# A change to a kernel

A Trainium2 kernel in Tile. Each change is traced through the code before it is run; then its result is given, and at the end why.

## The inputs

From the reference program:

~~~python
D_MODEL = 2048
BATCH = 1
SEQ = 256
DEPTH = 1
GLA_HEADS = 4
GLA_VAL = D_MODEL // 2
GLA_DV = GLA_VAL // GLA_HEADS
GLA_DK = GLA_DV // 2
GLA_KEY = GLA_HEADS * GLA_DK
GLA_LR = 16
GLA_TAU = 16.0
GLA_CHUNK = 64
RW_HEAD = 64
RW_WIDTH = D_MODEL // 2
RW_HEADS = RW_WIDTH // RW_HEAD
RW_W_LR = 64
RW_A_LR = 64
RW_G_LR = 128
RW_DECAY_SCALE = 0.606531
RW_LN_EPS = 64e-5
N_EXPERTS = 16
CAPACITY = 2
D_FF_EXPERT = D_MODEL // 2
DEEPNORM_ALPHA = (2 * DEPTH) ** 0.25
DEEPNORM_BETA = (8 * DEPTH) ** -0.25
LN_EPS = 1e-5
GLA_SPLITS = (GLA_KEY, GLA_KEY, GLA_VAL, GLA_VAL, GLA_LR, GLA_LR)
RW_SPLITS = (RW_WIDTH, RW_WIDTH, RW_WIDTH, RW_W_LR, RW_W_LR, RW_A_LR, RW_G_LR)
GLA_COLS = sum(GLA_SPLITS)
RW_COLS = sum(RW_SPLITS)
N_IN_COLS = GLA_COLS + RW_COLS + 2 * D_MODEL
kernel_name = 'hybrid_gla_rwkv7_ecmoe_deepnorm'
~~~

The reference program's inputs, by name, type and shape:

~~~text
x: float32 [1, 256, 2048]
w_in: float32 [1, 2048, 10592]
gla_a_up_f: float32 [1, 16, 512]
gla_a_bias_f: float32 [1, 512]
gla_a_up_b: float32 [1, 16, 512]
gla_a_bias_b: float32 [1, 512]
gla_norm_g: float32 [1, 1024]
rw_mu: float32 [1, 3392]
rw_w0_f: float32 [1, 1024]
rw_w_up_f: float32 [1, 64, 1024]
rw_w0_b: float32 [1, 1024]
rw_w_up_b: float32 [1, 64, 1024]
rw_a0: float32 [1, 1024]
rw_a_up: float32 [1, 64, 1024]
rw_g_up: float32 [1, 128, 1024]
rw_k_k: float32 [1, 1024]
rw_k_a: float32 [1, 1024]
rw_r_k: float32 [1, 16, 64]
rw_ln_g: float32 [1, 1024]
rw_ln_b: float32 [1, 1024]
w_up_gla: float32 [1, 1024, 2048]
w_up_rwkv: float32 [1, 1024, 2048]
w_out: float32 [1, 2048, 2048]
ln1_g: float32 [1, 2048]
ln1_b: float32 [1, 2048]
w_router: float32 [1, 2048, 16]
w1: float32 [1, 16, 2048, 1024]
w3: float32 [1, 16, 2048, 1024]
w2: float32 [1, 16, 1024, 2048]
ln2_g: float32 [1, 2048]
ln2_b: float32 [1, 2048]
~~~

## The kernel

This version passes the check below. Parts that the changes do not touch are left out, as marked.

~~~python
from contextlib import ExitStack
import concourse.bass as bass
import concourse.tile as tile
from concourse import mybir
import concourse._compat as _compat
def _warn_once_fixed(msg, *args, **kwargs):
    kwargs.pop("level", None)
_compat.warn_once_per_call_stack = _warn_once_fixed
_compat.log.warn_once_per_call_stack = _warn_once_fixed
try:
    import concourse.bass as _b
    _b.log.warn_once_per_call_stack = _warn_once_fixed
except Exception:
    pass
F32 = mybir.dt.float32
F32R = mybir.dt.float32r
I32 = mybir.dt.int32
U32 = mybir.dt.uint32
U8 = mybir.dt.uint8
AF = mybir.ActivationFunctionType
OP = mybir.AluOpType
AX = mybir.AxisListType
PSUM = bass.MemoryType.PSUM
DRAM = bass.MemoryType.DRAM
D = 2048
T = 256
KB = D // 128
HG, DK, DV = 4, 128, 256
NP = 8
DECAY = 0.606531
E, F, CAP = 16, 1024, 32
ALPHA = 2.0 ** 0.25
SCALE_Q = 128.0 ** -0.5
GQ, GK, GV, GG, GAF = 0, 512, 1024, 2048, 3072
RW = 3104
RR, RK, RV, RX = RW, RW + 1024, RW + 2048, RW + 3072
GATE_GLA, GATE_RW = 6496, 8544
PROWS = [
    ("mu", 0, 27), ("w0_f", 27, 8), ("w0_b", 35, 8), ("a0", 43, 8), ("k_k", 51, 8), ("k_a", 59, 8),
    ("r_k", 67, 8), ("ln_g", 75, 8), ("ln_b", 83, 8), ("bias_f", 91, 4), ("bias_b", 95, 4), ("norm_g", 99, 8),
]
POFF = {n: o for n, o, _ in PROWS}
def build(tc, x, w_in, gla_a_up_f, gla_a_bias_f, gla_a_up_b, gla_a_bias_b, gla_norm_g,
          rw_mu, rw_w0_f, rw_w_up_f, rw_w0_b, rw_w_up_b, rw_a0, rw_a_up, rw_g_up,
          rw_k_k, rw_k_a, rw_r_k, rw_ln_g, rw_ln_b, w_up_gla, w_up_rwkv, w_out,
          ln1_g, ln1_b, w_router, w1, w3, w2, ln2_g, ln2_b, out, dbg=None, stop=None):
    nc = tc.nc
    dbg = dbg or {}
    st = ExitStack()
    mm, act, dve, pool = nc.tensor.matmul, nc.scalar.activation, nc.vector, nc.gpsimd
    def tt(out_, a, b, op):
        dve.tensor_tensor(out_, a, b, op=op)
    def dump(name, ap):
        if name in dbg:
            nc.sync.dma_start(dbg[name], ap)
    nc.scalar.preload_act_table_set("natural_log_exp_and_others")
    const = st.enter_context(tc.tile_pool(name="const", bufs=1, side="left"))
    psum = st.enter_context(tc.tile_pool(name="psum", bufs=1, space=PSUM))
    dram = st.enter_context(tc.tile_pool(name="scratch", bufs=2, space=DRAM))
    def bank(tag):
        return psum.tile([128, 512], F32, tag=tag, name=tag, bufs=4)
    mid = st.enter_context(tc.tile_pool(name="mid", bufs=1, side="left"))
    phase_a, chain_pool = ExitStack(), ExitStack()
    sp = phase_a.enter_context(tc.tile_pool(name="pa", bufs=1, side="right"))
    cp = chain_pool.enter_context(tc.tile_pool(name="pc", bufs=1, side="left"))
    main_tags = {"wraw", "whi", "wlo", "shd", "am", "t2"}
    def S(shape, tag, bufs=1, dt=F32):
        return (mid if tag in ("t8", "t8b", "x16") else sp if tag in main_tags else cp).tile(shape, dt, tag=tag, name=tag, bufs=bufs)
    NRA, NRX, NRT, NRP, NRB = 9, 4, 2, 3, 7
    first = ["a"] * NRA + ["x"] * NRX + ["t"] * NRT + ["p"] * NRP + ["b"] * (NRB - 1)
    use = ["a"] * NRA + ["t"] * NRT + ["p"] * NRP + ["b"] * (NRB - 1) + ["x"] * NRX
    again = ["a"] * NRA + ["t"] * NRT + ["b"] * NRB
    ring_a, ring_b, ring_p, issued, taken, pair = [], [], [], {}, [0], []
    order = []
    def down_cols(gq):
        return [(0, D)] if gq < 3 else [(0, 1024), (1024, 512), (1536, 256), (1792, 128), (1920, 128)]
    def down_rows(n):
        return min(4, D // n)
    for gq in range(E // 4):
        for e in range(4 * gq, 4 * gq + 4):
            for u in range(D // 256):
                order += [wap[0, e, u * 256:u * 256 + 256, :].rearrange("(p k) f -> p k f", k=2) for wap in (w1, w3)]
        for c0, n in down_cols(gq):
            nf = down_rows(n)
            for f0 in range(0, F, nf * 128):
                order += [w2[0, e, f0:f0 + nf * 128, c0:c0 + n].rearrange("(k p) f -> p k f", p=128)
                          for e in range(4 * gq, 4 * gq + 4)]
    def prefetch(halves=False):
        i = len(issued)
        if i < len(first):
            slot = first[i]
            i = use.index(slot) + first[:i].count(slot)
        else:
            slot = again[(i - len(first)) % len(again)]
        ap = order[i]
        shape = list(ap.shape)
        if slot == "a":
            t = ring_a[0].tile(shape, F32, tag="ring_a", name="ring_a", bufs=NRA)
        elif slot == "x":
            if not pair:
                both = S([128, 2, 2048], "x16", 2)
                pair.extend((both[:, 0], both[:, 1]))
            t = pair.pop(0).rearrange("p (k f) -> p k f", k=shape[1])
        elif slot == "t":
            t = S(shape, "t8b", 2)
        elif slot == "p":
            t = ring_p[0].tile(shape, F32, tag="ring_p", name="ring_p", bufs=NRP)
        else:
            t = ring_b[0](shape)
        issued[i] = t
        if not halves:
            nc.sync.dma_start(t, ap)
            return None
        n = shape[1] // 2
        nc.sync.dma_start(t[:, 0:n], ap[:, 0:n])
        return lambda: nc.sync.dma_start(t[:, n:], ap[:, n:])
    def take():
        while taken[0] not in issued:
            prefetch()
        taken[0] += 1
        return issued[taken[0] - 1]
    def C(shape, name, dt=F32):
        return const.tile(shape, dt, tag=name, name=name)
    ident = C([128, 128], "ident")
    ones_blk = S([128, 128], "ones_blk")
    ones_dv = S([128, 128], "ones_dv")
    pool.memset(ident, 1.0)
    pool.affine_select(ident, ident, pattern=[[-1, 128]], compare_op=OP.is_equal, fill=0.0, base=0, channel_multiplier=1)
    def ccol(name, val):
        t = C([128, 1], name)
        dve.memset(t, val)
        return t
# ... lines 133 to 137 left out
    dve.memset(prow, 0.0)
    def rows(o, n, ap):
        nc.scalar.dma_start(prow[o:o + n, :], ap.rearrange("(a b) -> a b", b=128))
    region = ExitStack()
    region.enter_context(tc.manual_schedule())
    xt_hi = S([128, KB, T], "x16", 2, dt=F32R)
    xt_lo = S([128, KB, T], "x16", 2, dt=F32R)
    load = nc.sync.dma_start
    xr = {}
    for half in range(2):
        for t2 in range(2):
            xr[t2 * 2 + half] = S([128, 1024], *(("t4", 3) if half else ("t8b", 2)))
    def load_x(q):
        for t2 in range(2):
            load(xr[t2 * 2 + q // 2][:, q % 2 * 512:q % 2 * 512 + 512], x[0, t2 * 128:t2 * 128 + 128, q * 512:q * 512 + 512])
    load_x(0)
    def P(n, i):
        return prm[:, POFF[n] + i:POFF[n] + i + 1]
# ... lines 156 to 159 left out
    KU, RAWB, AHEAD, CB = 2, 3, 6, 9
# ... lines 161 to 163 left out
    W = w_in[0]
    def job(name, kind, loads, ncols, ops, evac, K=D):
        j = dict(name=name, kind=kind, loads=loads, ncols=ncols, ops=ops, evac=evac, nk=K // 128, raw={}, w={})
        jobs.append(j)
        flat_u.extend((j, u) for u in range(K // (128 * KU)))
        flat_k.extend((j, k) for k in range(K // 128))
    ptr = dict(u=0, k=0)
    early, pace = [], [0.0]
    EARLY_UP, EARLY_OUT = 0.02, 0.65
    def fetch():
# ... lines 174 to 177 left out
        raw = S([128, KU, j["ncols"]], "wraw", RAWB)
        for c0, n, ap in j["loads"]:
            load(raw[:, :, c0:c0 + n], ap[u * KU * 128:(u + 1) * KU * 128, :].rearrange("(k p) f -> p k f", p=128))
        j["raw"][u] = raw
        pace[0] += EARLY_OUT if j["ops"] is out_ops else EARLY_UP
        while early and pace[0] >= 1.0:
            pace[0] -= 1.0
            rest = early.pop(0)()
            if callable(rest):
                early.insert(0, rest)
        pace[0] = min(pace[0], 1.0)
    def split():
        if ptr["k"] >= len(flat_k):
# ... lines 191 to 194 left out
        lo = S([128, j["ncols"]], "wlo", CB, dt=F32R)
        act(hi, raw, AF.Copy)
        tt(lo, raw, hi, OP.subtract)
        j["w"][k] = (hi, lo)
        ptr["k"] += 1
# ... lines 200 to 203 left out
    def drain():
        if evacs:
            n, g = evacs[0]
            try:
                next(g)
            except StopIteration:
                evacs.pop(0)
                done.add(n)
    def stream():
        for _ in range(AHEAD):
            split()
        for j in jobs:
# ... lines 216 to 221 left out
            for k in range(nk):
# ... lines 223 to 225 left out
                if j["kind"] == "t":
                    for cb in range(nb):
                        o = banks[cb // 2][:, (cb % 2) * 256:(cb % 2) * 256 + 256]
                        sl = slice(cb * 128, cb * 128 + 128)
                        mm(o, whi[:, sl], hi(k), start=(st0 and cb % 2 == 0), stop=False, skip_group_check=True)
                        mm(o, whi[:, sl], lo(k), start=False, stop=False, skip_group_check=True)
                        mm(o, wlo[:, sl], hi(k), start=False, stop=st1, skip_group_check=True)
                        if cb < nb - 1:
                            yield 0.32
                else:
                    for t2 in range(2):
                        sl = slice(t2 * 128, t2 * 128 + 128)
                        o = banks[t2][:, 0:j["ncols"]]
                        mm(o, hi(k)[:, sl], whi, start=st0, stop=False)
                        mm(o, hi(k)[:, sl], wlo, start=False, stop=False)
                        mm(o, lo(k)[:, sl], whi, start=False, stop=st1)
                        if t2 == 0:
                            yield 0.00125 * j["ncols"]
                drain()
                yield 0.00125 * j["ncols"] if j["kind"] == "m" else 0.32
            evacs.append((j["name"], j["evac"](banks)))
    filler = stream()
    credit = [0.0]
    def pump(us):
        credit[0] += us
        while credit[0] > 0:
            w = next(filler, None)
            if w is None:
                credit[0] = 0.0
                drain()
                return
            credit[0] -= w
    def need(*names):
        while not all(n in done for n in names):
            if next(filler, None) is None:
                assert evacs
                drain()
    def run_chain(g):
        for w in g:
            pump(w)
    def cols(c, n):
        return W[:, c:c + n]
    def ops_x():
        return (lambda k: xt_hi[:, k, :]), (lambda k: xt_lo[:, k, :])
    def shift(src, nb, mb, dst, slot):
        pp = ppad[:, 2 * slot:2 * slot + nb]
        act(pp[:, :, 1:257], src.rearrange("p (a t) -> p a t", t=T)[:, 0:nb, :], AF.Copy)
        yield
        for b in range(nb):
            sm = S([128, T], "shs", 2)
            tt(sm, pp[:, b, 0:256], pp[:, b, 2:258], OP.add)
            act(dst[:, b], pp[:, b, 1:257], AF.Identity, scale=mu1[:, mb + b:mb + b + 1])
            dve.scalar_tensor_tensor(dst[:, b], sm, muh[:, mb + b:mb + b + 1], dst[:, b], op0=OP.mult, op1=OP.add)
            yield
    def cap(e):
        dve.tensor_scalar(e, e, 3e38, None, op0=OP.min)
    def sigm(e):
        act(e, e, AF.Ln, bias=c_one)
        act(e, e, AF.Exp, scale=-1.0)
    lx = S([128, 3, T], "lx")
# ... lines 286 to 294 left out
        act(sg, sg, AF.Exp, scale=-1.0)
# ... lines 296 to 305 left out
    spill = dram.tile([3, 1024, T], F32, tag="spill", name="spill", bufs=1)
    y_dram = [dram.tile([1024, T], F32, tag=f"yd{i}", name=f"yd{i}", bufs=1) for i in range(2)]
    gq_dram = dram.tile([2, 512, T], F32, tag="gqk", name="gqk", bufs=1)
    gv_dram = dram.tile([T, 1024], F32, tag="gvd", name="gvd", bufs=1)
    gg_dram = dram.tile([1024, T], F32, tag="ggd", name="ggd", bufs=1)
    gate_dram = dram.tile([8, 128, 1024], F32, tag="gate", name="gate", bufs=1)
    def rw_jobs():
# ... lines 313 to 315 left out
        for i in range(0, 12, 2):
            pair = blocks[i:i + 2]
            def ev(banks, pair=pair):
                for s, (g, n) in enumerate(pair):
                    t = S([128, 2, T], "shd", 2)
                    yield from shift(banks[s], 2, mu0[n] + 2 * g, t, s)
                    load(spill[n, g * 256:g * 256 + 256, :].rearrange("(a p) t -> p a t", p=128), t)
                    done.add(f"rw{g}{n}")
            if i == 2:
                job("lora", "t", [(0, 192, cols(RX, 192)), (192, 64, cols(GAF, 64)), (256, 128, cols(RX + 192, 128))], 384, ops_x, ev_lora)
            job(f"rw{i}", "t", [(s * 256, 256, cols(base[n] + g * 256, 256)) for s, (g, n) in enumerate(pair)], 512, ops_x, ev)
    def gla_jobs():
        for n, (c, sc) in enumerate(((GQ, SCALE_Q), (GK, 1.0))):
            def ev(b, n=n, sc=sc):
                for i in range(2):
                    t = S([128, 2, T], "shd", 2)
                    act(t, b[i].rearrange("p (a t) -> p a t", a=2), AF.Copy, scale=sc)
                    load(gq_dram[n, i * 256:i * 256 + 256, :].rearrange("(a p) t -> p a t", p=128), t)
                    yield
            job(f"gqk{n}", "t", [(0, 512, cols(c, 512))], 512, ops_x, ev)
        for s in range(2):
            def ev(b, s=s):
                for t2 in range(2):
                    t = S([128, 512], "shd", 2)
                    act(t, b[t2], AF.Copy)
                    load(gv_dram[t2 * 128:t2 * 128 + 128, s * 512:s * 512 + 512], t)
                    yield
            job(f"gv{s}", "m", [(0, 512, cols(GV + s * 512, 512))], 512, ops_x, ev)
        for s in range(2):
            def ev(b, s=s):
                for i in range(4):
# ... lines 347 to 358 left out
                    if i % 2:
                        c0 = s * 512 + i // 2 * 256
                        load(gg_dram[c0:c0 + 256, :].rearrange("(a p) t -> p a t", p=128), t)
            job(f"gg{s}", "t", [(0, 512, cols(GG + s * 512, 512))], 512, ops_x, ev)
    def gate_jobs():
        for s in range(8):
            def ev(b, s=s):
                for t2 in range(2):
                    ge = S([128, 512], "shd", 2)
                    act(ge, b[t2], AF.Exp, scale=-1.0)
                    yield
                    cap(ge)
                    yield
                    sigm(ge)
                    yield
                    load(gate_dram[s, :, t2 * 512:t2 * 512 + 512], ge)
# ... lines 375 to 378 left out
    def up_jobs(n, wap, first):
        for s in range(4):
            def ops(s=s):
                if ybox[n] is None:
                    return None
                yh = ybox[n]
                if (n, s) not in gates:
                    gates[n, s] = S([128, 2, 512], "t8b", 2)
                    load(gates[n, s].rearrange("p a f -> p (a f)"), gate_dram[n * 4 + s])
                return (lambda k: yh[:, 0, k, :]), (lambda k: yh[:, 1, k, :])
# ... lines 389 to 403 left out
    def out_ops():
        if mt_box[0] is None:
            return None
        return (lambda k: mt_box[0][:, k, :]), (lambda k: mt_box[1][k // 2][:, k % 2, :])
# ... lines 408 to 410 left out
    def out_jobs():
        stripes = [(0, 512), (512, 512), (1024, 512), (1536, 256), (1792, 256)]
        for s, (c0, n) in enumerate(stripes):
            def ev(b, s=s, c0=c0, n=n):
                if s == 0:
                    lbox.append(bank("ax")[:, 0:32].rearrange("p (a e) -> p a e", a=2))
                for t2 in range(2):
                    o = z[t2][:, c0:c0 + n]
                    dve.scalar_tensor_tensor(o, o, ALPHA, b[t2][:, 0:n], op0=OP.mult, op1=OP.add)
                    yield
                for t2 in range(2):
                    for c in range(c0, c0 + n, 256):
                        dve.bn_stats(bst[t2][:, c // 256, :], z[t2][:, c:c + 256])
                for kb0 in range(c0 // 128, (c0 + n) // 128, 2):
                    pss = [bank("ax") for _ in range(2)]
                    for t2 in range(2):
                        for j in range(2):
                            nc.tensor.transpose(pss[t2][:, j * 128:j * 128 + 128], z[t2][:, kb0 * 128 + j:kb0 * 128 + 256:2], ident)
                    yield
                    zts = []
                    for t2 in range(2):
                        zts.append(S([128, 2, 128], "shd", 2))
                        act(zts[t2], pss[t2][:, 0:256].rearrange("p (a t) -> p a t", a=2), AF.Copy)
                    yield
                    for t2 in range(2):
                        for j in range(2):
                            kb = kb0 + j
                            mm(lbox[0][:, t2, :], zts[t2][:, j, :], wr[:, kb, :], start=(kb + t2 == 0),
                               stop=(kb == KB - 1), skip_group_check=True)
                    yield
            job(f"out{s}", "m", [(0, n, w_out[0][:, c0:c0 + n])], n, out_ops, ev)
    rw_jobs()
    gla_jobs()
    gate_jobs()
    up_jobs(1, w_up_rwkv[0], True)
    up_jobs(0, w_up_gla[0], False)
    out_jobs()
    fetch()
# ... lines 449 to 464 left out
        ps = bank("ax")
# ... lines 466 to 477 left out
    ps = bank("ax")
# ... lines 479 to 523 left out
        ps = bank("ax")
# ... lines 525 to 536 left out
        ps = bank("ax")
# ... lines 538 to 568 left out
        pool.tensor_scalar(id2, ident, 2.0, None, op0=OP.mult)
    state = [{} for _ in range(5)]
    def v4(t):
        return t.rearrange("p a (c t) -> p a c t", c=4)
    def lw_load(g):
        lw = S([128, 3, 256], "lw", 2)
        gc = slice(g * 256, g * 256 + 256)
        load(lw[0:64, 0, :], rw_w_up_f[0][:, gc])
        load(lw[64:128, 0, :], rw_w_up_b[0][:, gc])
        load(lw[0:64, 1, :], rw_a_up[0][:, gc])
        load(lw[:, 2, :], rw_g_up[0][:, gc])
        return lw
    def rwkv_load(g):
        need(*[f"rw{g}{n}" for n in range(3)])
        t = []
        for n in range(3):
            t.append(S([128, 2, T], "ld", 3))
            load(t[n], spill[n, g * 256:g * 256 + 256, :].rearrange("(a p) t -> p a t", p=128))
        return t
# ... lines 588 to 600 left out
        ps = bank("ax")
# ... lines 602 to 626 left out
        act(a_, a_, AF.Ln, bias=c_one)
# ... lines 628 to 635 left out
        act(sq, sq, AF.Exp, scale=-0.5)
        act(a_, a_, AF.Exp, scale=-1.0)
# ... lines 638 to 672 left out
    def rwkv_group(g, st, ahead, before):
# ... lines 674 to 678 left out
        ps = bank("ax")
        for t2 in range(2):
# ... lines 681 to 688 left out
        sc1 = dram.tile([65536], F32, tag="sc1", name="sc1")
# ... lines 690 to 715 left out
        sc2 = dram.tile([65536], F32, tag="sc2", name="sc2")
# ... lines 717 to 747 left out
        ps = bank("ax")
# ... lines 749 to 764 left out
        for t in range(2, 16, 2):
            J = t + 1
# ... lines 767 to 789 left out
        ps = bank("ax")
# ... lines 791 to 796 left out
        ps = bank("ax")
# ... lines 798 to 807 left out
        ps = bank("ax")
# ... lines 809 to 814 left out
        c1 = S([128, 16, 32], "t2", T2B)
# ... lines 816 to 828 left out
        ps = bank("ax")
# ... lines 830 to 847 left out
        def small():
            ps = bank("ax")
            return ps[:, 0:256].rearrange("q (d p f) -> q d p f", d=2, p=2)
# ... lines 851 to 912 left out
    def rwkv_post(g, st):
# ... lines 914 to 927 left out
        yield 1.01
        act(var, var, AF.Ln, scale=1.0 / 64, bias=c_epsr)
        act(var, var, AF.Exp, scale=-0.5)
        pg = bank("ax")
# ... lines 932 to 936 left out
        ps = bank("ax")
        for p in range(2):
            for c in range(4):
                for h in range(2):
                    sl = slice(64 * h, 64 * h + 64)
                    mm(ps[sl, p * T + c * 64:p * T + c * 64 + 64], yt[sl, c, p, :], ident[sl, sl], start=True, stop=True)
        yo = S([128, 2, T], "t2", T2B)
        for p in range(2):
            act(yo[:, p, :], ps[:, p * T:p * T + T], AF.Identity, bias=P("ln_b", p0 + p), scale=P("ln_g", p0 + p))
        tt(yo, yo, bv, OP.add)
        tt(yo, pg.rearrange("p (a t) -> p a t", a=2), yo, OP.mult)
# ... lines 948 to 950 left out
    def gla_load(hp):
        need("gqk0", "gqk1", f"gv{hp}", f"gg{hp}")
        h0 = 2 * hp
        lw = S([128, 3, 256], "lw", 2)
        pool.memset(lw[64:96, 0:2, :], 0.0)
        load(lw[64:80, 0, :], gla_a_up_f[0][:, h0 * 128:h0 * 128 + 256])
        load(lw[80:96, 1, :], gla_a_up_b[0][:, h0 * 128:h0 * 128 + 256])
        q_, k_ = [S([128, 2, T], "ld", 3) for _ in range(2)]
        for n, t in enumerate((q_, k_)):
            load(t, gq_dram[n, h0 * 128:h0 * 128 + 256, :].rearrange("(a p) t -> p a t", p=128))
        return q_, k_, lw
    def gla_pair(hp, ld, ahead, side):
# ... lines 963 to 965 left out
        rst_g = S([128, 512], "ud")
        pool.memset(rst_g, 1.0)
        pool.memset(rst_g.rearrange("p (a b) -> p a b", b=128)[:, :, 0:1], 0.0)
        cums = S([128, 2, 2, T], "av")
        for d, nm in enumerate(("bias_f", "bias_b")):
            ps = bank("ax")
            mn = S([128, 2, T], "t2", T2B)
# ... lines 973 to 975 left out
            for h in range(2):
                o = ps[:, h * T:h * T + T]
                act(ab[:, h, :], o, AF.Abs, bias=P(nm, h0 + h))
                dve.tensor_scalar(mn[:, h, :], o, P(nm, h0 + h), 0.0, op0=OP.add, op1=OP.min)
            yield 5.86
            act(ab, ab, AF.Exp, scale=-1.0)
            act(ab, ab, AF.Ln, bias=c_one)
            yield 0.76
            tt(mn, mn, ab, OP.subtract)
            cs = cums[:, d]
            dve.tensor_tensor_scan(cs.rearrange("p a t -> p (a t)"), rst_g, mn.rearrange("p a t -> p (a t)"), 0.0,
                                   op0=OP.mult, op1=OP.add)
            lg.append((mn, cs))
            yield 0.69
        v_tm = S([128, 2, 512], "t4", 3)
# ... lines 991 to 994 left out
        Bx = S([128, 2, T], "t2", T2B)
        tt(Bx, lg[1][1], lg[1][0], OP.subtract)
        att = S([128, 2, 2, T], "t4", 3)
        ps = bank("ax")
# ... lines 999 to 1005 left out
        IT = 1.0 / 16.0
        def bl(t, s):
            return t.rearrange("p a t -> p (a t)").rearrange("p (b u) -> p b u", u=2 * s)
        def sums(s):
            DFt, DBt = [S([128, 2, T], "t2p", 4) for _ in range(2)]
            if s == 128:
                tt(DFt[:, :, 0:128], Fc[:, :, 127:128].broadcast_to([128, 2, 128]), Fc[:, :, 0:128], OP.subtract)
                tt(DBt[:, :, 0:128], lg[1][1][:, :, 127:128].broadcast_to([128, 2, 128]), Bx[:, :, 0:128], OP.subtract)
            else:
                n = 512 // (2 * s)
                tt(bl(DFt, s), bl(Fc, s), bl(Fc, s)[:, :, s - 1:s].broadcast_to([128, n, 2 * s]), OP.subtract)
                tt(bl(DBt, s), bl(Bx, s), bl(Bx, s)[:, :, s:s + 1].broadcast_to([128, n, 2 * s]), OP.subtract)
            return DFt, DBt
        def exps(s, DFt, DBt):
# ... lines 1020 to 1031 left out
        def scale(qe, ke):
            tt(ke, ke, k_, OP.mult)
            tt(qe, qe, q_, OP.mult)
            return qe, ke
# ... lines 1036 to 1039 left out
        ex = [exps(levels[0], *df.pop(0))]
        df.append(sums(levels[2]))
        yield 1.30
        sc = [scale(*ex.pop(0))]
        ex.append(exps(levels[1], *df.pop(0)))
        yield 1.94
        for li, s in enumerate(levels):
            qe, ke = sc.pop(0)
            if li + 1 < len(levels):
                sc.append(scale(*ex.pop(0)))
            if li + 2 < len(levels):
                ex.append(exps(levels[li + 2], *df.pop(0)))
            if li + 3 < len(levels):
                df.append(sums(levels[li + 3]))
            yield 1.22
            ps = bank("ax")
# ... lines 1056 to 1061 left out
            for j in range(2):
                if s == 128:
                    act(att[:, :, j, (1 - j) * 128:(1 - j) * 128 + 128], pv[:, :, j, :], AF.Copy)
                else:
                    dve.copy_predicated(att[:, :, j, j * 128:j * 128 + 128],
# ... lines 1067 to 1071 left out
        for h in range(2):
# ... lines 1073 to 1078 left out
            act(osq, po, AF.Square)
            pos.append((po, osq))
        yield 0.52
        for h in range(2):
            po, osq = pos[h]
            pr = bank("ax")
            for vh in range(2):
                mm(pr[:, 0:T], ones_dv, osq[:, vh * T:vh * T + T], start=(vh == 0), stop=(vh == 1))
            rs = S([128, T], "t2", T2B)
            act(rs, pr[:, 0:T], AF.Ln, bias=c_eps)
            act(rs, rs, AF.Exp, scale=-0.5)
            yield 0.70
            yg = S([128, 2, T], "t2", T2B)
            for vh in range(2):
                cb = (h0 + h) * 2 + vh
                dve.scalar_tensor_tensor(yg[:, vh, :], po[:, vh * T:vh * T + T], P("norm_g", cb), rs, op0=OP.mult, op1=OP.mult)
            cb = (h0 + h) * 2
            tt(yg, yg, gs[:, 2 * h:2 * h + 2, :], OP.mult)
# ... lines 1097 to 1100 left out
    def load_y(n, tag, bufs):
        yr = S([128, NP, T], "t8", 2)
        load(yr, y_dram[n].rearrange("(a p) t -> p a t", p=128))
        yield 13.60
        yh = S([128, 2, NP, T], tag, bufs, dt=F32R)
        for q in range(4):
            sl = slice(2 * q, 2 * q + 2)
            act(yh[:, 0, sl], yr[:, sl], AF.Copy)
            tt(yh[:, 1, sl], yr[:, sl], yh[:, 0, sl], OP.subtract)
            yield 0.77
        ybox[n] = yh
    def merge_t():
        mt_hi = S([128, KB, T], "am", 1, dt=F32R)
        for s in range(4):
# ... lines 1115 to 1120 left out
            for kq in range(2 * s, 2 * s + 2):
                ps = bank("ax")
                for j in range(2):
                    kb = kq * 2 + j
                    for t2 in range(2):
                        nc.tensor.transpose(ps[:, j * 256 + t2 * 128:j * 256 + t2 * 128 + 128],
                                            merged[:, t2, kb * 128:kb * 128 + 128], ident)
                hi = mt_hi[:, kq * 2:kq * 2 + 2, :]
                pv = ps.rearrange("p (a t) -> p a t", a=2)
                act(hi, pv, AF.Copy)
                mt_lo = S([128, 2, T], "t2", T2B, dt=F32R)
                tt(mt_lo, pv, hi, OP.subtract)
                mt_box[1].append(mt_lo)
                yield 0.05
            if s == 0:
                for t2 in range(2):
                    z.append(S([128, D], "t8", 2))
                    load(z[t2], x[0, t2 * 128:t2 * 128 + 128, :])
    pump(2.00)
    run_chain(setup())
    need("lora")
    def all_chains():
# ... lines 1143 to 1158 left out
        def ahead(g):
            def f():
                if g < 4:
                    return beside(rwkv_prep(g, rwkv_load(g), state[g]))
                state[4]["ld"] = gla_load(0)
                return lambda us: 0.0
            return f
# ... lines 1166 to 1169 left out
        before = beside(iter(()))
# ... lines 1171 to 1178 left out
        ring_a.append(st.enter_context(tc.tile_pool(name="ra", bufs=1, side="left", reuse_waits="tile")))
        early.extend([lambda: prefetch(True)] * NRA)
        yield from load_y(0, "x16", 2)
        yield from merge_t()
    run_chain(all_chains())
    early.extend([lambda: prefetch(True)] * (NRX + NRT))
    need("out4")
    while early:
        rest = early.pop(0)()
        if callable(rest):
            rest()
    mv = C([128, 2, 2], "mv1")
    rs = C([128, 2, 2], "rs1")
    def ln_stats(bs, mv, rs):
        for t2 in range(2):
            dve.bn_aggr(mv[:, t2, :], bs[t2].rearrange("p a f -> p (a f)"))
        act(rs[:, :, 0:1], mv[:, :, 1:2], AF.Ln, bias=c_eps)
        act(rs[:, :, 0:1], rs[:, :, 0:1], AF.Exp, scale=-0.5)
    ln_stats(bst, mv, rs)
    dve.scalar_tensor_tensor(rs[:, :, 1:2], mv[:, :, 0:1], -1.0, rs[:, :, 0:1], op0=OP.mult, op1=OP.mult)
    af_ = C([128, 2, 16], "aff")
    for t2 in range(2):
        dve.scalar_tensor_tensor(af_[:, t2, :], rsum[:, 0, :], rs[:, t2, 1:2], rsum[:, 1, :], op0=OP.mult, op1=OP.add)
        dve.scalar_tensor_tensor(af_[:, t2, :], lbox[0][:, t2, :], rs[:, t2, 0:1], af_[:, t2, :], op0=OP.mult, op1=OP.add)
    phase_a.close()
    phase_b = st.enter_context(tc.tile_pool(name="pb", bufs=1, side="right", reuse_waits="tile"))
    def B(shape, tag, bufs=1, dt=F32):
        return phase_b.tile(shape, dt, tag=tag, name=tag, bufs=bufs)
    ring_b.append(lambda shape: B(shape, "ring", NRB))
    temp = ring_b[0]([128, KB, 128])
    small = [temp[0:16, 2 * i:2 * i + 2, :].rearrange("p a t -> p (a t)") for i in range(4)]
    ahead_pool = ExitStack()
    ring_p.append(ahead_pool.enter_context(tc.tile_pool(name="pp", bufs=1, side="right", reuse_waits="tile")))
# ... lines 1212 to 1214 left out
    dve.tensor_reduce(mx, af_, axis=AX.X, op=OP.max)
    tt(af_, af_, mx.broadcast_to([128, 2, 16]), OP.subtract)
    act(af_, af_, AF.Exp)
    act(z[1], z[1], AF.Identity, bias=rs[:, 1, 1:2], scale=rs[:, 1, 0:1])
    act(z[0][:, 0:1024], z[0][:, 0:1024], AF.Identity, bias=rs[:, 0, 1:2], scale=rs[:, 0, 0:1])
    pool.tensor_scalar(z[0][:, 1024:2048], z[0][:, 1024:2048], mv[:, 0, 0:1], rs[:, 0, 0:1], op0=OP.subtract, op1=OP.mult)
    zn = z
    dve.tensor_reduce(mx, af_, axis=AX.X, op=OP.add)
# ... lines 1223 to 1225 left out
    ps = bank("ax")
    for t2 in range(2):
        nc.tensor.transpose(ps[0:16, t2 * 128:t2 * 128 + 128], af_[:, t2, :], ident)
    vals = small[0]
    dve.tensor_copy(vals, ps[0:16, 0:T])
    gv = C([16, CAP], "gv")
    for r in range(CAP // 8):
        sl = slice(r * 8, r * 8 + 8)
# ... lines 1234 to 1241 left out
    ps = bank("ax")
    for t2 in range(2):
        nc.tensor.transpose(ps[:, t2 * 16:t2 * 16 + 16], pos[:, t2 * 128:t2 * 128 + 128], ident[0:16, 0:16])
    post = C([128, 2, 16, 1], "post")
    dve.tensor_copy(post, ps[:, 0:32].rearrange("p (a e o) -> p a e o", a=2, o=1))
    oh = B([128, 2, 16, CAP], "oh")
    def one_hot(e0, n):
        tt(oh[:, :, e0:e0 + n], post[:, :, e0:e0 + n].broadcast_to([128, 2, n, CAP]),
           slot_no.rearrange("p (o q s) -> p o q s", o=1, q=1).broadcast_to([128, 2, n, CAP]), OP.is_equal)
    one_hot(0, 4)
    xe0 = ring_b[0]([128, KB, 128])
    acc, pairs = [], []
    ohf = oh.rearrange("p a e s -> p a (e s)")
    def gather(xe, gq, dq):
        ps = bank("ax")
        for j in range(2):
            db = dq * 2 + j
            for t2 in range(2):
                mm(ps[:, j * 128:j * 128 + 128], zn[t2][:, dq * 256 + j:dq * 256 + 256:2], ohf[:, t2, gq * 128:gq * 128 + 128],
                   start=(t2 == 0), stop=(t2 == 1))
        for j in range(2):
            db = dq * 2 + j
            if j:
                act(xe[:, db, :], ps[:, j * 128:j * 128 + 128], AF.Identity, bias=ln1b[:, db:db + 1], scale=ln1g[:, db:db + 1])
            else:
                dve.tensor_scalar(xe[:, db, :], ps[:, j * 128:j * 128 + 128], ln1g[:, db:db + 1], ln1b[:, db:db + 1],
                                  op0=OP.mult, op1=OP.add)
    late, ohts = [], []
    def L(shape, tag, bufs=1, dt=F32):
        return late[0].tile(shape, dt, tag=tag, name=tag, bufs=bufs)
    rows_ = []
    def slots():
        one_hot(4, 12)
        oht = L([128, 4, T], "oht")
        ohts.append(oht)
        ogf = []
        for t2 in range(2):
            og = L([128, 16, CAP], "h1", 2)
            tt(og, oh[:, t2], af_[:, t2, :].rearrange("p (e o) -> p e o", o=1).broadcast_to([128, 16, CAP]), OP.mult)
            ogf.append(og.rearrange("p e s -> p (e s)"))
        for gp in range(2):
            ps = bank("ax")
            for i in range(2):
                for t2 in range(2):
                    gq = 2 * gp + i
                    nc.tensor.transpose(ps[:, i * T + t2 * 128:i * T + t2 * 128 + 128], ogf[t2][:, gq * 128:gq * 128 + 128], ident)
            act(oht[:, 2 * gp:2 * gp + 2, :], ps.rearrange("p (i t) -> p i t", i=2), AF.Copy)
        lnrow = L([16, 512], "lnrow")
        rows_.append(lnrow)
        for i, ap in enumerate((ln1_g, ln1_b, ln2_g, ln2_b)):
            nc.scalar.dma_start(lnrow[4 * i:4 * i + 4, :], ap[0].rearrange("(a f) -> a f", f=512))
    def bcast(i, dc):
        ps = bank("ax")
        j = 4 * i + dc
        mm(ps, ident[0:16, j:j + 1].broadcast_to([16, 128]), rows_[0], start=True, stop=True)
        return ps
    def init_acc():
        pairs.extend(S([128, 2, D], "x16", 2) for _ in range(2))
        acc.extend(pairs[0][:, t2] for t2 in range(2))
        for dc in range(4):
            sl = slice(dc * 512, dc * 512 + 512)
            g_ = bcast(0, dc)
            b_ = bcast(1, dc)
            for t2 in range(2):
                dve.scalar_tensor_tensor(acc[t2][:, sl], zn[t2][:, sl], ALPHA, g_, op0=OP.mult, op1=OP.mult)
                dve.scalar_tensor_tensor(acc[t2][:, sl], b_, ALPHA, acc[t2][:, sl], op0=OP.mult, op1=OP.add)
    bs2 = [C([128, 8, 6], f"bs2{t2}") for t2 in range(2)]
    ln2 = []
    for gq in range(4):
        xe = pairs[1][:, gq % 2].rearrange("p (k t) -> p k t", t=128) if gq else xe0
        hids = []
        for e4 in range(4):
            e = gq * 4 + e4
            ps = bank("mm")
            for u in range(KB // 2):
                if e4 == 0:
                    for v in range(2 if u == 0 else 1):
                        if u + v + (u > 0) < KB // 2:
                            gather(xe, gq, u + v + (u > 0))
                wt = [take(), take()]
                for k in range(2):
                    kb = 2 * u + k
                    for q in range(4):
                        mm(ps[32 * q:32 * q + 32, :], xe[:, kb, e4 * 32:e4 * 32 + 32], wt[q // 2][:, k, (q % 2) * 512:(q % 2) * 512 + 512],
                           start=(kb == 0), stop=(kb == KB - 1))
            if e == 0:
                ahead_pool.close()
                late.append(st.enter_context(tc.tile_pool(name="pl", bufs=1, side="right", reuse_waits="tile")))
                region.close()
                slots()
            sg_ = L([128, 512], "sig")
            h1 = L([128, 512], "h1", 2)
            up_, lo_ = slice(64, 128), slice(0, 64)
            act(sg_[up_], ps[lo_], AF.Exp, scale=-1.0)
            act(h1[up_], ps[lo_], AF.Copy)
            dve.tensor_scalar(sg_[up_], sg_[up_], 1.0, None, op0=OP.add)
            dve.reciprocal(sg_[up_], sg_[up_])
            tt(h1[up_], h1[up_], sg_[up_], OP.mult)
            tt(h1[up_], ps[up_], h1[up_], OP.mult)
            pt = bank("ax")
            for fb in range(4):
                nc.tensor.transpose(pt[:, fb * 64:fb * 64 + 64], h1[up_, fb * 128:fb * 128 + 128], ident[up_, up_])
            hd = L([128, 4, 2, 32], "hid", 8)
            act(hd, pt[:, 0:256].rearrange("p (a b c) -> p a b c", a=4, b=2), AF.Copy)
            hids.append(hd)
        if gq == 0:
            init_acc()
        if gq == 3:
            for i in range(2):
                t = S([128, D], "t8", 2)
                for dc in range(4):
                    act(t[:, dc * 512:dc * 512 + 512], bcast(2 + i, dc), AF.Copy)
                ln2.append(t)
        for c0, n in down_cols(gq):
            nf = down_rows(n)
            parts = [(c, min(512, c0 + n - c)) for c in range(c0, c0 + n, 512)]
            pss = [bank("mm") for _ in parts]
            for f0 in range(0, F // 128, nf):
                wt = [take() for _ in range(4)]
                for j in range(nf):
                    fb = f0 + j
                    for (c, m), ps in zip(parts, pss):
                        for e4 in range(4):
                            mm(ps[32 * e4:32 * e4 + 32, 0:m], hids[e4][:, fb % 4, fb // 4, :], wt[e4][:, j, c - c0:c - c0 + m],
                               start=(fb == 0), stop=(fb == F // 128 - 1))
            for (c, m), ps in zip(parts, pss):
                eo = L([128, 512], "eo", 2)
                act(eo[:, 0:m], ps[:, 0:m], AF.Copy)
                for t2 in range(2):
                    p2 = bank("ax")
                    mm(p2[:, 0:m], ohts[0][:, gq, t2 * 128:t2 * 128 + 128], eo[:, 0:m], start=True, stop=True)
                    o = acc[t2][:, c:c + m]
                    tt(o, o, p2[:, 0:m], OP.add)
                    if gq == 3:
                        for c1 in range((c + m - 1) // 256 * 256 if m == 128 else c, c + m, 256) if (c + m) % 256 == 0 else ():
                            dve.bn_stats(bs2[t2][:, c1 // 256, :], acc[t2][:, c1:c1 + 256])
    mv = C([128, 2, 2], "mv2")
    rs = C([128, 2, 2], "rs2")
    ln_stats(bs2, mv, rs)
    dve.scalar_tensor_tensor(rs[:, :, 1:2], mv[:, :, 0:1], -1.0, rs[:, :, 0:1], op0=OP.mult, op1=OP.mult)
    g2, b2 = ln2
    parts = []
    for i in range(8):
        t2, sl = i // 4, slice(i % 4 * 512, i % 4 * 512 + 512)
        parts.append((t2, sl, acc[t2][:, sl], out[0, t2 * 128:t2 * 128 + 128, sl]))
    def by_dve(i):
        t2, sl, o, dst = parts[i]
        dve.scalar_tensor_tensor(o, o, mv[:, t2, 0:1], g2[:, sl], op0=OP.subtract, op1=OP.mult)
        dve.scalar_tensor_tensor(o, o, rs[:, t2, 0:1], b2[:, sl], op0=OP.mult, op1=OP.add)
        nc.sync.dma_start(dst, o)
    def add_b(i, eng):
        t2, sl, o, dst = parts[i]
        eng.tensor_tensor(o, o, b2[:, sl], op=OP.add)
        nc.sync.dma_start(dst, o)
    for i in range(4, 8):
        t2, sl, o, dst = parts[i]
        act(o, o, AF.Identity, bias=rs[:, t2, 1:2], scale=rs[:, t2, 0:1])
        pool.tensor_tensor(o, o, g2[:, sl], op=OP.mult)
    add_b(7, pool)
    by_dve(0)
    by_dve(1)
    add_b(4, dve)
    by_dve(2)
    add_b(5, dve)
    add_b(6, dve)
    by_dve(3)
    st.close()
_INS = ['x', 'w_in', 'gla_a_up_f', 'gla_a_bias_f', 'gla_a_up_b', 'gla_a_bias_b', 'gla_norm_g',
        'rw_mu', 'rw_w0_f', 'rw_w_up_f', 'rw_w0_b', 'rw_w_up_b', 'rw_a0', 'rw_a_up', 'rw_g_up',
        'rw_k_k', 'rw_k_a', 'rw_r_k', 'rw_ln_g', 'rw_ln_b', 'w_up_gla', 'w_up_rwkv', 'w_out',
        'ln1_g', 'ln1_b', 'w_router', 'w1', 'w3', 'w2', 'ln2_g', 'ln2_b']
def kernel(**inputs):
    import numpy as _np
    import concourse.bacc as _bacc
    import concourse.tile as _tile
    from concourse import mybir as _mybir
    from concourse.bass_utils import run_bass_kernel_spmd as _run
    nc = _bacc.Bacc("TRN2", target_bir_lowering=False, num_devices=1, dynamic_dma_scratch_size=512)
    arrays, args = {}, []
    for name in _INS:
        a = _np.ascontiguousarray(inputs[name])
        arrays[f"in_{name}_dram"] = a
        args.append(nc.dram_tensor(f"in_{name}_dram", a.shape, _mybir.dt.from_np(a.dtype), kind="ExternalInput").ap())
    args.append(nc.dram_tensor("out_0_dram", (1, T, D), F32, kind="ExternalOutput").ap())
    with _tile.TileContext(nc) as tc:
        build(tc, *args)
    r = _run(nc, [arrays], core_ids=[0])
    return r.results[0]["out_0_dram"]
~~~

## The check

Each version is built for the chip and then run in the instruction-level simulator with its race detector on. The run must end, and the outputs must be finite and agree with the reference within bounds. A version can fail by a data race, a semaphore race, a deadlock, NaN or inf, wrong values, a read of memory that it has not written, or a refusal by the build. The simulator fills memory that was never written with NaN and refuses most reads of bytes that still belong to an earlier tile. Tile gives a tile its slot at its first write; tiles of one tag take their slots in the order in which the code first writes them, while other ready work may be reordered; a deadlock over slots is found when the kernel is built.

## Change 1, to the kernel above

~~~diff
--- before.py
+++ after.py
@@ -72,19 +72,17 @@
     again = ["a"] * NRA + ["t"] * NRT + ["b"] * NRB
     ring_a, ring_b, ring_p, issued, taken, pair = [], [], [], {}, [0], []
     order = []
-    def down_cols(gq):
-        return [(0, D)] if gq < 3 else [(0, 1024), (1024, 512), (1536, 256), (1792, 128), (1920, 128)]
-    def down_rows(n):
-        return min(4, D // n)
+    def down_pieces(gq):
+        n = F // 128 if gq < 3 else F // 128 - 2
+        return [(f, 1, 0, D) for f in range(n)] + [(n, 2, c0, m) for c0, m in
+                                                   ((0, 512), (512, 512), (1024, 512), (1536, 256), (1792, 256)) if gq == 3]
     for gq in range(E // 4):
         for e in range(4 * gq, 4 * gq + 4):
             for u in range(D // 256):
                 order += [wap[0, e, u * 256:u * 256 + 256, :].rearrange("(p k) f -> p k f", k=2) for wap in (w1, w3)]
-        for c0, n in down_cols(gq):
-            nf = down_rows(n)
-            for f0 in range(0, F, nf * 128):
-                order += [w2[0, e, f0:f0 + nf * 128, c0:c0 + n].rearrange("(k p) f -> p k f", p=128)
-                          for e in range(4 * gq, 4 * gq + 4)]
+        for f, nf, c0, n in down_pieces(gq):
+            order += [w2[0, e, f * 128:(f + nf) * 128, c0:c0 + n].rearrange("(k p) f -> p k f", p=128)
+                      for e in range(4 * gq, 4 * gq + 4)]
     def prefetch(halves=False):
         i = len(issued)
         if i < len(first):
@@ -1288,7 +1286,7 @@
             act(oht[:, 2 * gp:2 * gp + 2, :], ps.rearrange("p (i t) -> p i t", i=2), AF.Copy)
         lnrow = L([16, 512], "lnrow")
         rows_.append(lnrow)
-        for i, ap in enumerate((ln1_g, ln1_b, ln2_g, ln2_b)):
+        for i, ap in enumerate((ln1_g, ln1_b, ln2_g)):
             nc.scalar.dma_start(lnrow[4 * i:4 * i + 4, :], ap[0].rearrange("(a f) -> a f", f=512))
     def bcast(i, dc):
         ps = bank("ax")
@@ -1307,6 +1305,11 @@
                 dve.scalar_tensor_tensor(acc[t2][:, sl], b_, ALPHA, acc[t2][:, sl], op0=OP.mult, op1=OP.add)
     bs2 = [C([128, 8, 6], f"bs2{t2}") for t2 in range(2)]
     ln2 = []
+    rk = C([128, 2, 2], "rk")
+    def scale_g(c, m):
+        for t2 in range(2):
+            o = acc[t2][:, c:c + m]
+            tt(o, o, ln2[0][:, c:c + m], OP.mult)
     for gq in range(4):
         xe = pairs[1][:, gq % 2].rearrange("p (k t) -> p k t", t=128) if gq else xe0
         hids = []
@@ -1347,64 +1350,66 @@
         if gq == 0:
             init_acc()
         if gq == 3:
-            for i in range(2):
-                t = S([128, D], "t8", 2)
-                for dc in range(4):
-                    act(t[:, dc * 512:dc * 512 + 512], bcast(2 + i, dc), AF.Copy)
-                ln2.append(t)
-        for c0, n in down_cols(gq):
-            nf = down_rows(n)
-            parts = [(c, min(512, c0 + n - c)) for c in range(c0, c0 + n, 512)]
-            pss = [bank("mm") for _ in parts]
-            for f0 in range(0, F // 128, nf):
-                wt = [take() for _ in range(4)]
-                for j in range(nf):
-                    fb = f0 + j
-                    for (c, m), ps in zip(parts, pss):
-                        for e4 in range(4):
-                            mm(ps[32 * e4:32 * e4 + 32, 0:m], hids[e4][:, fb % 4, fb // 4, :], wt[e4][:, j, c - c0:c - c0 + m],
-                               start=(fb == 0), stop=(fb == F // 128 - 1))
-            for (c, m), ps in zip(parts, pss):
+            ln2.extend(S([128, D], "t8", 2) for _ in range(2))
+            for dc in range(4):
+                act(ln2[0][:, dc * 512:dc * 512 + 512], bcast(2, dc), AF.Copy)
+            for i, ap in enumerate((ln2_g, ln2_b)):
+                nc.scalar.dma_start(ln2[1][i:i + 1, :], ap)
+            dve.memset(rk, 1.0)
+        pss = [bank("mm") for _ in range(4)]
+        for f, nf, c0, n in down_pieces(gq):
+            wt = [take() for _ in range(4)]
+            for j in range(nf):
+                fb = f + j
+                for c in range(c0, c0 + n, 512):
+                    m = min(512, n)
+                    for e4 in range(4):
+                        mm(pss[c // 512][32 * e4:32 * e4 + 32, c % 512:c % 512 + m], hids[e4][:, fb % 4, fb // 4, :],
+                           wt[e4][:, j, c - c0:c - c0 + m], start=(fb == 0), stop=(fb == F // 128 - 1), skip_group_check=True)
+            if f + nf < F // 128:
+                continue
+            for c in range(c0, c0 + n, 512):
+                m = min(512, n)
                 eo = L([128, 512], "eo", 2)
-                act(eo[:, 0:m], ps[:, 0:m], AF.Copy)
+                act(eo[:, 0:m], pss[c // 512][:, c % 512:c % 512 + m], AF.Copy)
+                p2s = [bank("ax") for _ in range(2)]
                 for t2 in range(2):
-                    p2 = bank("ax")
-                    mm(p2[:, 0:m], ohts[0][:, gq, t2 * 128:t2 * 128 + 128], eo[:, 0:m], start=True, stop=True)
+                    mm(p2s[t2][:, 0:m], ohts[0][:, gq, t2 * 128:t2 * 128 + 128], eo[:, 0:m], start=True, stop=True)
+                for t2 in range(2):
                     o = acc[t2][:, c:c + m]
-                    tt(o, o, p2[:, 0:m], OP.add)
-                    if gq == 3:
-                        for c1 in range((c + m - 1) // 256 * 256 if m == 128 else c, c + m, 256) if (c + m) % 256 == 0 else ():
+                    tt(o, o, p2s[t2][:, 0:m], OP.add)
+                if gq == 3:
+                    for t2 in range(2):
+                        for c1 in range(c, c + m, 256):
                             dve.bn_stats(bs2[t2][:, c1 // 256, :], acc[t2][:, c1:c1 + 256])
+                    if c + m < D:
+                        scale_g(c, m)
     mv = C([128, 2, 2], "mv2")
     rs = C([128, 2, 2], "rs2")
+    spare = ring_b[0]([128, 4, 128])
+    diag, rkt = spare[:, 0:2, :], spare[0:2, 2:4, :].rearrange("p a t -> p (a t)")
     ln_stats(bs2, mv, rs)
-    dve.scalar_tensor_tensor(rs[:, :, 1:2], mv[:, :, 0:1], -1.0, rs[:, :, 0:1], op0=OP.mult, op1=OP.mult)
-    g2, b2 = ln2
-    parts = []
+    for t2 in range(2):
+        dve.scalar_tensor_tensor(rk[:, t2, 0:1], mv[:, t2, 0:1], -1.0, rs[:, t2, 0:1], op0=OP.mult, op1=OP.mult)
+    ps = bank("ax")
+    for t2 in range(2):
+        nc.tensor.transpose(ps[0:2, t2 * 128:t2 * 128 + 128], rk[:, t2, :], ident)
+    act(rkt, ps[0:2, 0:256], AF.Copy)
+    scale_g(1792, 256)
+    for t2 in range(2):
+        dve.tensor_scalar(diag[:, t2, :], ident, rs[:, t2, 0:1], None, op0=OP.mult)
     for i in range(8):
-        t2, sl = i // 4, slice(i % 4 * 512, i % 4 * 512 + 512)
-        parts.append((t2, sl, acc[t2][:, sl], out[0, t2 * 128:t2 * 128 + 128, sl]))
-    def by_dve(i):
-        t2, sl, o, dst = parts[i]
-        dve.scalar_tensor_tensor(o, o, mv[:, t2, 0:1], g2[:, sl], op0=OP.subtract, op1=OP.mult)
-        dve.scalar_tensor_tensor(o, o, rs[:, t2, 0:1], b2[:, sl], op0=OP.mult, op1=OP.add)
-        nc.sync.dma_start(dst, o)
-    def add_b(i, eng):
-        t2, sl, o, dst = parts[i]
-        eng.tensor_tensor(o, o, b2[:, sl], op=OP.add)
-        nc.sync.dma_start(dst, o)
-    for i in range(4, 8):
-        t2, sl, o, dst = parts[i]
-        act(o, o, AF.Identity, bias=rs[:, t2, 1:2], scale=rs[:, t2, 0:1])
-        pool.tensor_tensor(o, o, g2[:, sl], op=OP.mult)
-    add_b(7, pool)
-    by_dve(0)
-    by_dve(1)
-    add_b(4, dve)
-    by_dve(2)
-    add_b(5, dve)
-    add_b(6, dve)
-    by_dve(3)
+        t2, sl = i % 2, slice(i // 2 * 512, i // 2 * 512 + 512)
+        o = acc[t2][:, sl]
+        ps = bank("mm" if i % 2 else "ax")
+        by_act = i in (1, 4, 7)
+        mm(ps, rkt[:, t2 * 128:t2 * 128 + 128], ln2[1][0:2, sl], start=True, stop=not by_act)
+        if by_act:
+            mm(ps, diag[:, t2, :], o, start=False, stop=True)
+            act(o, ps, AF.Copy)
+        else:
+            dve.scalar_tensor_tensor(o, o, rs[:, t2, 0:1], ps, op0=OP.mult, op1=OP.add)
+        nc.sync.dma_start(out[0, t2 * 128:t2 * 128 + 128, sl], o)
     st.close()
 _INS = ['x', 'w_in', 'gla_a_up_f', 'gla_a_bias_f', 'gla_a_up_b', 'gla_a_bias_b', 'gla_norm_g',
         'rw_mu', 'rw_w0_f', 'rw_w_up_f', 'rw_w0_b', 'rw_w_up_b', 'rw_a0', 'rw_a_up', 'rw_g_up',
~~~

### Trace

1. The hunks, in order.
- H1: `down_cols`/`down_rows` become `down_pieces`; this alters the w2 entries of `order` for gq 3 (ring tile shapes and count).
- H2: `lnrow` is loaded from three vectors, rows 0:12 of 16; read by `bcast`.
- H3: new const tile `rk` [128,2,2]; new `scale_g` on `acc` with `ln2[0]`.
- H4: `ln2` tiles (tag t8), two DMAs into `ln2[1]` rows 0 and 1, memset of `rk`; down loop on four "mm" banks with column slices, `p2s` on "ax", `bn_stats`, `scale_g`.
- H5: `spare` (tag ring), `diag`, `rkt`, a transpose into "ax", final matmuls on alternating "ax"/"mm", output DMAs.

2. H1, shape of the list. For gq 0, n = 8 and the filter `if gq == 3` empties the second list: pieces (f,1,0,2048) for f = 0..7. The old code gave nf = min(4,1) = 1 and eight pieces of the same shape, so these groups are unchanged. For gq 3, n = 6: six full rows, then (6,2,c0,m) for five column ranges. That is 11 pieces × 4 experts = 44 entries in `order`, and the down loop calls `take()` 4 times per piece over the same function: 44. Counts agree. Largest tile: [128,1,2048] fp32, 8 KiB per partition, as before; the tail tiles [128,2,512] and [128,2,256] are smaller.

3. H2, writes. The DMA loop is now `for i, ap in enumerate((ln1_g, ln1_b, ln2_g))` into `lnrow[4 * i:4 * i + 4, :]`. With i = 0, 1, 2 this writes partitions 0:4, 4:8, 8:12. The tile is still `lnrow = L([16, 512], "lnrow")`. Partitions 12:16 were written by the removed `ln2_b` DMA. Does any other line write them? `lnrow` is allocated and filled inside `slots()`, which is printed in full, and holds no memset. Its only other name is `rows_[0]`, used only in `bcast`. Partitions 12:16 have no writer.

4. H2, reads. `bcast` is untouched: `mm(ps, ident[0:16, j:j + 1].broadcast_to([16, 128]), rows_[0], start=True, stop=True)`. The moving operand is the whole `rows_[0]`, 16 partitions × 512, contracted over K = 16. The selector column picks row j by weight 1 and gives weight 0 to the rest, but all 16 rows are streamed. The highest j now used is 4·2+3 = 11, so rows 12:16 never carry weight 1; they are still read in every call.

5. H2, first call and content of the bytes. Order in the code: gq 0, e = 0 runs `slots()`; after the four experts `if gq == 0: init_acc()` calls `bcast(0, 0)` with j = 0. This is the first read of rows 12:16. What lies there? The pool "pl" opens at `late.append(... tc.tile_pool(name="pl", bufs=1, side="right", reuse_waits="tile"))` directly after `ahead_pool.close()`. Pool "pp", on the same right side, held three ring_p tiles of 8 KiB filled by 128-partition DMAs, and itself opened after `phase_a.close()` freed the right-side pool "pa" (wraw, whi, wlo, shd, am, t2, mostly 128-partition tiles). `lnrow` takes 2 KiB per partition in that reused region. The bytes at partitions 12:16 therefore most likely still belong to an earlier tile, and the simulator refuses such a read. If the address had never been written, the fill is NaN, and the matmul reads those bytes all the same. In both cases the cause is a read of memory this tile never wrote, on every schedule.

6. H4, PSUM accumulation for gq 3. At f = 0, c = 0, 512, 1024, 1536 write `pss[0..3]` columns 0:512, each e4 in its own quadrant with `start=(fb == 0)`. The Trainium skill's PSUM page states that the first matmul clears bits per bank and written quadrant, so the four e4 groups are independent. f = 1..5 accumulate. Piece (6,2,1536,256) has m = 256 and writes `pss[3][:, 0:256]` for fb 6, 7; piece (6,2,1792,256) writes `pss[3][:, 256:512]` since 1792 % 512 = 256. No later start clears bits, so both halves add onto fb 0..5.

7. H4, evacuation. `act(eo[:, 0:m], pss[3][:, 0:256])` and the later matmuls into 256:512 share one bank and come from two engines; both touch the one tile `pss[3]`, and Tile serialises same-bank pairs of two engines within a tensor. The test `f + nf < F // 128` skips until f + nf = 8: f = 7 for gq < 3, and all five tail pieces for gq 3. Each column range is evacuated once. Four "mm" banks live equal `bufs=4`; the experts' `ps` were last read before `hd`, which the down matmuls need anyway. Two `p2s` fit in four "ax" slots.

8. H4, statistics. `bn_stats` indices c1 // 256 run 0,1 | 2,3 | 4,5 | 6 | 7: all eight written. Each `scale_g(c, m)` follows the stats of its range on the same `acc` bytes. The last range is skipped by `c + m < D` and scaled by `scale_g(1792, 256)` later. `ln2[0]` is fully written by four copies; `ln2[1]` rows 0 and 1 are written by DMAs of shape [1, D] and only `ln2[1][0:2, sl]` is read.

9. H5, algebra and writers. `rk` is set to 1.0, then column 0 becomes −mean·rstd. The transpose gives `rkt` row 0 = −mean·rstd, row 1 = 1, so `ps` = −mean·rstd·g + b with K = 2. Adding rstd·(acc·g), by the vector op or by `diag` with `start=False`, gives the layer norm. `diag` is `spare[:, 0:2]`, `rkt` is `spare[0:2, 2:4]`: disjoint, each written before its read. The vector op has one PSUM input. In the `by_act` case the K = 2 matmul (row tile at partition 0) and the K = 128 matmul write one bank; both start at row 0, and the Trainium skill's TensorE page states matmuls finish in program order, but differing tile sizes leave a lesser doubt. `spare` needs a ring slot; all weights are consumed by then, so one is released.

10. Weighing. The read in steps 3 to 5 is certain on every schedule and comes at `init_acc` in gq 0, in code order ahead of H4's gq 3 branch and H5. The doubt of step 9 is only possible and comes at the end. The forecast is a failure at the first `bcast` matmul, reading `lnrow` partitions 12:16 that still hold an earlier tile's data; a NaN report is the second most likely form.

Verdict before the run: it reads memory that it has not written, or goes out of bounds (chance of passing: 4 in 100).

### Result

The version read memory that it had not written, or went out of bounds.

~~~text
RuntimeError: Attempt to read data for sbuf tensor lnrow_10876 (id: 1688) accessed memory that's potentially conflicting with
  - ring_p_10681 (line 105, 
~~~

## Trying a fix

Steps 3 to 5 found this: the message's `lnrow_10876` conflicts with `ring_p_10681`, and its list is cut there. A repair must end the read of partitions 12:16 or have `lnrow` written there. Sizing `lnrow` and the `bcast` selector to 12 rows suits three vectors, without restoring the dropped load.

~~~diff
--- before.py
+++ after.py
@@ -1285,5 +1285,5 @@
                     nc.tensor.transpose(ps[:, i * T + t2 * 128:i * T + t2 * 128 + 128], ogf[t2][:, gq * 128:gq * 128 + 128], ident)
             act(oht[:, 2 * gp:2 * gp + 2, :], ps.rearrange("p (i t) -> p i t", i=2), AF.Copy)
-        lnrow = L([16, 512], "lnrow")
+        lnrow = L([12, 512], "lnrow")
         rows_.append(lnrow)
         for i, ap in enumerate((ln1_g, ln1_b, ln2_g)):
@@ -1292,5 +1292,5 @@
         ps = bank("ax")
         j = 4 * i + dc
-        mm(ps, ident[0:16, j:j + 1].broadcast_to([16, 128]), rows_[0], start=True, stop=True)
+        mm(ps, ident[0:12, j:j + 1].broadcast_to([12, 128]), rows_[0], start=True, stop=True)
         return ps
     def init_acc():
~~~

Three DMAs of four rows fill all 12 rows, and the largest selector row is 4·2+3 = 11, so every streamed row is written and each selected value is unchanged. Both operands contract over K = 12 and no space is added. The remaining risk is a fault in the new tail that the early stop hid, such as the slot for `spare` or the mixed K = 2 and K = 128 accumulation; both look sound. Chance of passing: 87 in 100.

The patched version passed the check.

The pass confirms that the read of unwritten `lnrow` rows was the fault, and that no later hunk fails the check. The patched version was not run on a chip. The patch cures the fault: `bcast` now contracts over the 12 rows that three DMAs fill. It adds no order and gives up nothing of the change; the dropped load of `ln2_b` into `lnrow` stays dropped. The other hunks ran only together, so none is proven alone.

## Why change 1 failed

The deciding rule comes from the check: most reads of bytes that still belong to an earlier tile are refused, this matmul's among them, whatever weight the matmul gives them. Before the change the same matmul was protected by the fourth DMA, `ln2_b`, which wrote 12:16.

On a chip those four rows are multiplied by zero. Leftover finite values would add nothing, so likely only the checker objects to them; a leftover NaN or inf would still spoil the sum. This was not run on a chip.

The trace in hindsight. Steps 3 to 5 decided it and hold. Step 5's "most likely still belong to an earlier tile" was a guess about placement, and its "128-partition" for `whi` rested on a left-out allocation; the message bears out the form that step 10 put first, not the NaN form. The patched version keeps the K = 2 and K = 128 matmuls on one bank, the shared `pss[3]` and `spare`; none fails the check, and step 9's doubt about differing tile sizes stays open for the chip.

To carry over. When a change removes one of several writes that fill partition ranges of a tile, compare the ranges still written with the range each reader takes. A selector matmul reads every partition it contracts over, those with weight zero included.
